# Fused transformer blocks with rotary attention and hi/lo split matmuls

A Trainium2 kernel in Tile, and a series of changes to it. Each change is traced through the code, then its result is given.

`Stream` loads weight items into four `rawp` slots, splits each into an `F32R` part `hi` and a residual `lo`, or folds an item of `w_ada` into an accumulator. `gemm` issues three matmuls per k-tile, column half of up to 512 columns and row half into PSUM, and calls `evac` for a column half as soon as that half's matmuls of the last item are traced. Between matmuls `gemm` calls `pump`, which advances the generator at the head of the deque `side`, so attention and set-up work is traced in between. The input projection runs in panels of k-tiles whose sums are added into the six `P` tiles. Tracked dependencies follow the order in which the code traces its reads and writes, and the large tiles share twelve slots of tag `b8`.

## The inputs

The reference program's inputs, by name, type and shape:

~~~text
x: float32 [1, 256, 2048]
c: float32 [1, 2048]
positions: int32 [1, 256]
w_ada: float32 [1, 2048, 12288]
b_ada: float32 [1, 12288]
g_pre_attn: float32 [1, 2048]
w_in: float32 [1, 2048, 6144]
g_out_a: float32 [1, 128]
lambda_q1: float32 [1, 64]
lambda_k1: float32 [1, 64]
lambda_q2: float32 [1, 64]
lambda_k2: float32 [1, 64]
g_subln_b: float32 [1, 128]
w_out: float32 [1, 2048, 2048]
g_post_attn: float32 [1, 2048]
g_pre_ffn: float32 [1, 2048]
w_gate: float32 [1, 2048, 5632]
w_up: float32 [1, 2048, 5632]
w_down: float32 [1, 5632, 2048]
g_post_ffn: float32 [1, 2048]
mem_2: float32 [1, 256, 2048]
positions_2: int32 [1, 256]
g_mix_2: float32 [1, 2048]
w_in_2: float32 [1, 2048, 5008]
g_cq_2: float32 [1, 512]
g_ckv_2: float32 [1, 256]
w_qb_2: float32 [1, 512, 1536]
w_kvb_2: float32 [1, 256, 2048]
w_out_2: float32 [1, 2048, 2048]
g_cross_2: float32 [1, 2048]
g_mem_2: float32 [1, 2048]
w_q_cross_2: float32 [1, 2048, 512]
w_k_cross_2: float32 [1, 2048, 512]
w_v_cross_2: float32 [1, 2048, 512]
w_o_cross_2: float32 [1, 512, 2048]
g_mlp_2: float32 [1, 2048]
w_up_2: float32 [1, 2048, 8192]
w_down_2: float32 [1, 8192, 2048]
g_final_2: float32 [2048]
~~~

## The kernel

This version passes the check below. Parts that the changes do not touch are left out, as marked.

~~~python
import math
from collections import deque
from contextlib import ExitStack, nullcontext
import numpy as np
import concourse.bass as bass
import concourse.tile as tile
from concourse import mybir
from concourse._compat import with_exitstack
F32 = mybir.dt.float32
F32R = mybir.dt.float32r
I32 = mybir.dt.int32
AF = mybir.ActivationFunctionType
ALU = mybir.AluOpType
AX = mybir.AxisListType
PSUM = bass.MemoryType.PSUM
D = 2048
OFF4 = 100
EPS = 1e-6
NEG = -1e30
LOW = -3e38
ADD, SUB, MUL, MAX, MIN = ALU.add, ALU.subtract, ALU.mult, ALU.max, ALU.min
def prio(tc, off):
    return tc.high_priority(off) if off else nullcontext()
class Item:
    def __init__(self, loads, nk, w, kts=None, fold=None):
        self.loads, self.nk, self.w, self.kts, self.fold = loads, nk, w, kts, fold
        self.raw = None
        self.parts = []
        if fold is None:
            per = max(1, 1024 // w)
            self.pieces = [list(range(a, min(a + per, nk))) for a in range(0, nk, per)]
        else:
            self.pieces = [None]
class Stream:
    def __init__(self, tc, rawp, hip, lop, bufs, ahead):
        self.tc, self.nc, self.rawp, self.hip, self.lop = tc, tc.nc, rawp, hip, lop
        self.items, self.flat = [], []
        self.loaded = self.split = self.held = 0
        self.bufs, self.ahead = bufs, ahead
    def add(self, item):
        item.pos = len(self.items)
        self.items.append(item)
        self.flat += [(item, i) for i in range(len(item.pieces))]
        item.last = len(self.flat) - 1
        return item
    def load(self):
        while self.held < self.bufs and self.loaded < len(self.items):
            it = self.items[self.loaded]
            self.loaded += 1
            self.held += 1
            it.raw = self.rawp.tile([128, it.nk, it.w], F32, name="raw")
            for dst, src in it.loads:
                self.nc.sync.dma_start(dst(it.raw), src)
    def upto(self, n):
        nc = self.nc
        self.load()
        while self.split < min(n, len(self.flat)):
            item, i = self.flat[self.split]
            if item.pos >= self.loaded:
                return
            self.split += 1
            if item.fold is not None:
                with prio(self.tc, -OFF4):
                    item.fold(item.raw)
                self.held -= 1
                self.load()
                continue
            ks = item.pieces[i]
            a, b = ks[0], ks[-1] + 1
            hi = self.hip.tile([128, b - a, item.w], F32R, name="hi")
            lo = self.lop.tile([128, b - a, item.w], F32R, name="lo")
            nc.scalar.copy(hi, item.raw[:, a:b])
            nc.vector.tensor_tensor(lo, item.raw[:, a:b], hi.bitcast(F32), op=SUB)
            for k in ks:
                item.parts.append((item.kts[k], hi[:, k - a], lo[:, k - a]))
            if i == len(item.pieces) - 1:
                self.held -= 1
                self.load()
    def use(self, item):
        self.upto(item.last + 1)
        assert len(item.parts) == item.nk
        self.upto(item.last + 1 + self.ahead)
        return item.parts
class Unit:
    def __init__(self, items, halves):
        self.items, self.halves = items, halves
@with_exitstack
def fused_blocks_kernel(ctx: ExitStack, tc: tile.TileContext, io, out):
    nc = tc.nc
    V, A, G, T = nc.vector, nc.scalar, nc.gpsimd, nc.tensor
    cst = ctx.enter_context(tc.tile_pool(name="cst", bufs=1))
    big = ctx.enter_context(tc.tile_pool(name="big", bufs=12))
    rawp = ctx.enter_context(tc.tile_pool(name="rawp", bufs=4))
    hip = ctx.enter_context(tc.tile_pool(name="hip", bufs=5))
    lop = ctx.enter_context(tc.tile_pool(name="lop", bufs=5))
    scr = ctx.enter_context(tc.tile_pool(name="scr", bufs=2))
    sml = ctx.enter_context(tc.tile_pool(name="sml", bufs=4))
    accp = ctx.enter_context(tc.tile_pool(name="accp", bufs=4, space=PSUM))
    mip = ctx.enter_context(tc.tile_pool(name="mip", bufs=4, space=PSUM))
    def b8(shape, name, dt=F32):
        return big.tile(shape, dt, name=name, tag="b8")
    def sc2(shape, name, dt=F32):
        return scr.tile(shape, dt, name=name, tag="s2", bufs=6)
    def sc1(shape, name):
        return scr.tile(shape, F32, name=name, tag="s1", bufs=7)
    def sm(n, name):
        return sml.tile([128, n], F32, name=name, tag="sm", bufs=24)
    def bank():
        return mip.tile([128, 512], F32, name="mi")
    S = Stream(tc, rawp, hip, lop, 4, 4)
    OFF1 = 200
    OFF2 = 200
    OFF3 = 200
    def wsrc(w, r0, nk, c0, n):
        return w[r0:r0 + 128 * nk, c0:c0 + n].rearrange("(k p) n -> p k n", p=128)
    def witem(w, kt0, nk, cols, kbase=0):
        wd = sum(n for _, n in cols)
        loads, o = [], 0
        for c0, n in cols:
            loads.append((lambda raw, o=o, n=n: raw[:, :, o:o + n], wsrc(w, kt0 * 128, nk, c0, n)))
            o += n
        return Item(loads, nk, wd, [kbase + kt0 + k for k in range(nk)])
    def unit(w, k0, k1, cols, between=None):
        wd = sum(n for _, n in cols)
        step = min(2 if wd > 512 else 4, k1 - k0)
        items = []
        for kt in range(k0, k1, step):
            items.append(S.add(witem(w, kt, min(step, k1 - kt), cols)))
            if between:
                for it in between.pop(0) if between else []:
                    S.add(it)
        halves = [(a, min(512, wd - a)) for a in range(0, wd, 512)]
        return Unit(items, halves)
    def spread(extra, n):
        q, r = divmod(len(extra), n)
        res, i = [], 0
        for j in range(n):
            m = q + (1 if j < r else 0)
            res.append(extra[i:i + m])
            i += m
        return res
    sil = cst.tile([128, 16], F32, name="sil")
    def folds(dests, n):
        st = {"acc": None, "left": 16 * len(dests)}
        items = []
        nk = min(8, 2048 // n)
        for d, c0 in enumerate(dests):
            for kt in range(0, 16, nk):
                m = min(nk, 16 - kt)
                def fold(raw, d=d, kt=kt, m=m):
                    if st["acc"] is None:
                        st["acc"] = b8([128, len(dests), n], "ada")
                    acc = st["acc"][:, d]
                    st["left"] -= m
                    for k in range(m):
                        s = sil[:, kt + k:kt + k + 1]
                        if kt + k == 0:
                            V.tensor_scalar(acc, raw[:, k], s, None, op0=MUL)
                        else:
                            V.scalar_tensor_tensor(acc, raw[:, k], s, acc, op0=MUL, op1=ADD)
                items.append(Item([(lambda raw: raw, wsrc(io["w_ada"], kt * 128, m, c0, n))], m, n, fold=fold))
        return st, items
    PANELS = (4, 6, 6)
    kp = [sum(PANELS[:p]) for p in range(len(PANELS) + 1)]
    last = len(PANELS) - 1
    pan = [folds([D + kp[p] * 128, kp[p] * 128], PANELS[p] * 128) for p in range(last + 1)]
    ada_gta, ada_scf, ada_shf, ada_gtf = (folds([i * D], D) for i in (2, 4, 3, 5))
    for it in pan[0][1]:
        S.add(it)
    u_in = []
    for p in range(last + 1):
        n = -(-PANELS[p] // 2)
        if p < last:
            ex = spread(pan[p + 1][1], 6 * n - 3) + [[]] * 3
        else:
            ex = spread(ada_gta[1], 6 * n)
        u_in.append([unit(io["w_in"], kp[p], kp[p + 1], [(u * 1024, 1024)], ex[u * n:u * n + n]) for u in range(6)])
    ex = spread(ada_scf[1] + ada_shf[1], 15) + [[]]
    u_out = [[unit(io["w_out"], 8 * h, 8 * h + 8, [(c * 1024, 1024)], ex[h * 8 + c * 4:h * 8 + c * 4 + 4])
              for c in range(2)] for h in range(2)]
    ffw = [(i * 1024, min(1024, 5632 - i * 1024)) for i in range(6)]
    u_gate, u_up, u_down = [], [], []
    def plan_down(w, i):
        k0 = i * 8
        k1 = k0 + ffw[i][1] // 128
        return [unit(w, k0, k1, [(c * 1024, 1024)]) for c in range(2)]
# ... lines 187 to 198 left out
    u2_v = unit(w2, 0, 16, [(2880, 1024)])
    u2_qb = [unit(io["w_qb_2"], 0, 4, [(c, min(1024, 1536 - c))]) for c in (0, 1024)]
    u2_kvb = [unit(io["w_kvb_2"], 0, 2, [(c * 1024, 1024)]) for c in range(2)]
    u2_out = {h: [unit(io["w_out_2"], 8 * h, 8 * h + 8, [(c * 1024, 1024)]) for c in range(2)] for h in (1, 0)}
# ... lines 203 to 211 left out
    u_down2.append([unit(io["w_down_2"], 56, 64, [(c * 1024, 1024)]) for c in range(2)])
    side = deque()
    def pump():
        while side:
            try:
                next(side[0])
                return
            except StopIteration:
                side.popleft()
    def drain(until=None):
        while side and (until is None or until in side):
            pump()
    debt = [0.0]
    def gemm(u, xh, xl, evac, rate=1.0, pre=None):
        ps = {}
        ni = len(u.items)
        for i, item in enumerate(u.items):
            parts = S.use(item)
            for c0, n in u.halves:
                for kt, wh, wl in parts:
                    first = kt == u.items[0].kts[0]
                    last = kt == u.items[-1].kts[-1]
                    for t in range(2):
                        if (c0, t) not in ps:
                            ps[c0, t] = accp.tile([128, 512], F32, name="acc")
                        p = ps[c0, t][:, :n]
                        T.matmul(p, xh(kt, t), wh[:, c0:c0 + n], start=first, stop=False)
                        T.matmul(p, xh(kt, t), wl[:, c0:c0 + n], start=False, stop=False)
                        T.matmul(p, xl(kt, t), wh[:, c0:c0 + n], start=False, stop=last)
                        debt[0] += rate
                        while debt[0] >= 1:
                            debt[0] -= 1
                            pump()
                if i == ni - 1:
                    for t in range(2):
                        evac(c0, n, t, ps[c0, t][:, :n])
            if pre and i in pre:
                pre[i]()
    CW = 128 + 3 * 384 + 96
    consts = cst.tile([128, CW], F32, name="consts")
# ... lines 252 to 267 left out
    ones = cst.tile([128, 128], F32, name="ones")
    G.memset(ones, 1.0)
    mhalf = cst.tile([128, 8], F32, name="mhalf")
    G.memset(mhalf, -0.5)
    def rstd_of(ss, n, width, name="rstd", pool=None):
        m = sm(n, name + "m")
        V.tensor_scalar(m, ss, 1.0 / width, EPS, op0=MUL, op1=ADD)
        r = pool.tile([128, n], F32, name=name) if pool else sm(n, name)
        G.tensor_tensor(r, m, mhalf[:, :n], op=ALU.pow)
        return r
    pt = bank()
    T.transpose(pt[:, :64], va, ident[:64, :64])
    ca = cst.tile([128, 64], F32, name="ca")
# ... lines 281 to 283 left out
    V.tensor_scalar(bsc, bsc, 1.0, None, op0=ADD)
    def square_sum(src, acc, junk=None):
        if junk is None:
            junk = sc2([128, 1024], "junk", mybir.dt.bfloat16)[:, :src.shape[-1]]
        A.activation(junk, src, AF.Square, accum_out=acc)
    ssx = sm(4, "ssx")
    for t in range(2):
        for j in range(2):
            square_sum(xs[t][:, j * 1024:(j + 1) * 1024], ssx[:, t * 2 + j:t * 2 + j + 1])
    ssx2 = sm(2, "ssx2")
    V.tensor_reduce(ssx2, ssx.rearrange("p (t j) -> p t j", t=2), axis=AX.X, op=ADD)
# ... lines 295 to 297 left out
    cb = cst.tile([128, 120], F32, name="cb")
    sincos = cst.tile([128, 2, 192], F32, name="sincos")
    neglam = cst.tile([128, 1], F32, name="neglam")
    def setup_rest():
# ... lines 302 to 341 left out
        yield
        V.tensor_tensor(neglam, ls[:, 1:2], ls[:, 0:1], op=SUB)
        V.tensor_scalar(neglam, neglam, -(0.8 - 0.6 * math.exp(-0.3 * 0)), None, op0=ADD)
    bscf, bshf, gpf = cb[:, 0:16], cb[:, 16:32], cb[:, 32:48]
    gmix, gcross, gmem, gmlp = (cb[:, 48 + 16 * i:64 + 16 * i] for i in range(4))
    gcq, gckv = cb[:, 112:116], cb[:, 116:118]
    gouta, gsub = cb[:, 118:119], cb[:, 119:120]
    def columns(st, d, n):
        assert st["left"] == 0
        ps = bank()
        for j in range(n):
            T.matmul(ps[:, j:j + 1], st["acc"][:, d, j * 128:(j + 1) * 128], ones[:, 0:1], start=True, stop=True)
        return ps
    P = [b8([128, 2, 1024], f"p{u}") for u in range(6)]
    def mod_parts(hi, lo, src, kts, gs, bs):
        for i in range(0, len(kts), 2):
            ps = bank()
            m = min(2, len(kts) - i)
            for j in range(m):
                kt = kts[i + j]
                for t in range(2):
                    T.transpose(ps[:, j * 256 + t * 128:j * 256 + (t + 1) * 128],
                                src[t][:, kt * 128:(kt + 1) * 128], ident)
            tm = sc2([128, 2, 256], "tm")
            for j in range(m):
                A.activation(tm[:, j], ps[:, j * 256:(j + 1) * 256], AF.Identity,
                             scale=gs(i + j), bias=bs(i + j))
            A.copy(hi[:, i:i + m], tm[:, :m])
            V.tensor_tensor(lo[:, i:i + m], tm[:, :m], hi[:, i:i + m].bitcast(F32), op=SUB)
    def gain_parts(hi, lo, ps, w, g):
        A.activation(hi, ps, AF.Copy, scale=g)
        V.scalar_tensor_tensor(lo, ps, g, hi.bitcast(F32), op0=MUL, op1=SUB)
    hpan = {}
    def panel(p):
        n, k = PANELS[p], kp[p]
        st = pan[p][0]
        ps = columns(st, 0, n)
        gs = sm(n, "gs")
        bs = sm(n, "bs")
        V.tensor_tensor(gs, ps[:, 0:n], bsc[:, k:k + n], op=ADD)
        V.tensor_tensor(gs, gs, gpa[:, k:k + n], op=MUL)
        ps = columns(st, 1, n)
        V.tensor_tensor(bs, ps[:, 0:n], bsh[:, k:k + n], op=ADD)
        if n <= 4:
            h = b8([128, 2, n, 256], "hpan", F32R)
            hi, lo = h[:, 0], h[:, 1]
        else:
            hi, lo = (b8([128, n, 256], "hpan", F32R) for _ in range(2))
        mod_parts(hi, lo, xs, [k + i for i in range(n)], lambda i: gs[:, i:i + 1], lambda i: bs[:, i:i + 1])
        hpan[p] = hi, lo
    S.upto(len(pan[0][1]))
    panel(0)
    side.append(setup_rest())
    def rope_ops(views, tab, t0, w, n):
        off, step = tab
        cs = sincos[:, 0, off:off + w * step:step][:, None, :].to_broadcast([128, n, w])
        sn = sincos[:, 1, off:off + w * step:step][:, None, :].to_broadcast([128, n, w])
        for a, b in views:
            t1 = sc2([128, n, w], "rt1")
            t2 = sc2([128, n, w], "rt2")
            G.tensor_tensor(t1, b, sn, op=MUL)
            G.tensor_tensor(t2, a, sn, op=MUL)
            V.tensor_tensor(a, a, cs, op=MUL)
            V.tensor_tensor(b, b, cs, op=MUL)
            V.tensor_tensor(a, a, t1, op=SUB)
            V.tensor_tensor(b, b, t2, op=ADD)
    def heads(ap, e, rot, off=0, h0=0, h1=None):
        v = ap.rearrange("p (h e) -> p h e", e=e)
        if h1 is not None:
            v = v[:, h0:h1]
        return v[:, :, off:off + rot // 2], v[:, :, off + rot // 2:off + rot]
    def softmax(ps, bias, scale, den, tag="u"):
        u = sc1([128, 384], tag)
        m = sm(2, "mx")
        for t, (a, b) in enumerate(((0, 128), (128, 384))):
            V.tensor_tensor_reduce(u[:, a:b], ps[:, a:b], bias[:, a:b], 1.0, LOW, ADD, MAX, m[:, t:t + 1])
        V.tensor_scalar(m, m, -scale, None, op0=MUL)
        for t, (a, b) in enumerate(((0, 128), (128, 384))):
            A.activation(u[:, a:b], u[:, a:b], AF.Exp, bias=m[:, t:t + 1], scale=scale, accum_out=den[:, t:t + 1])
        return u
    def p_transpose(u):
        ps = bank()
        for j in range(3):
            T.transpose(ps[:, j * 128:(j + 1) * 128], u[:, j * 128:(j + 1) * 128], ident)
        pT = sc1([128, 384], "pT")
        A.copy(pT, ps[:, :384])
        return pT
    def pv(pT, v0, v1):
        ps = bank()
        T.matmul(ps[:, 0:128], pT[:, 0:128], v0, start=True, stop=True)
        T.matmul(ps[:, 128:256], pT[:, 128:256], v0, start=True, stop=False)
        T.matmul(ps[:, 128:256], pT[:, 256:384], v1, start=False, stop=True)
        return ps
    def pipeline(n, stages, lag=(0, 1, 3, 4)):
        st = [dict() for _ in range(n)]
        for tick in range(n + lag[-1]):
            for s in reversed(range(len(stages))):
                h = tick - lag[s]
                if 0 <= h < n:
                    r = stages[s](h, st[h])
                    if r is not None:
                        yield from r
                    yield
    def norm_out(ps, den, dst):
        rd = sm(2, "rd")
        V.reciprocal(rd, den)
        ss = sm(2, "ssh")
        for t in range(2):
            jk = sc1([128, 128], "jk2")
            A.activation(jk, ps[:, t * 128:(t + 1) * 128], AF.Square, scale=rd[:, t:t + 1], accum_out=ss[:, t:t + 1])
        rs = rstd_of(ss, 2, 128, "rsh")
        G.tensor_tensor(rs, rs, rd, op=MUL)
        for t in range(2):
            A.activation(dst[t], ps[:, t * 128:(t + 1) * 128], AF.Copy, scale=rs[:, t:t + 1])
    def plain_out(ps, den, dst):
        rd = sm(2, "rd")
        V.reciprocal(rd, den)
        for t in range(2):
            A.activation(dst[t], ps[:, t * 128:(t + 1) * 128], AF.Copy, scale=rd[:, t:t + 1])
    def score2(ps, qT, kT, start=True, stop=True):
        T.matmul(ps[:, 0:128], qT[:, 0:128], kT[:, 0:128], start=start, stop=stop)
        T.matmul(ps[:, 128:384], qT[:, 128:256], kT[:, 0:256], start=start, stop=stop)
    def tr_pair(srcs):
        ps = bank()
        for j, s in enumerate(srcs):
            T.transpose(ps[:, j * 128:(j + 1) * 128], s, ident)
        return ps
    def rope_a():
        for t in range(2):
            for pp in P[0:2]:
                for hh in range(0, 8, 4):
                    rope_ops([heads(pp[:, t], 128, 128, 0, hh, hh + 4)], (t * 64, 1), t, 64, 4)
                    yield
    def attn_a():
        qa, ka, va_ = P[0], P[1], P[2]
        sc = 128 ** -0.5
        def s0(h, st):
            c = slice(h * 128, (h + 1) * 128)
            ps = tr_pair([qa[:, 0, c], qa[:, 1, c], ka[:, 0, c], ka[:, 1, c]])
            st["qk"] = sc2([128, 512], "qk")
            A.copy(st["qk"], ps)
        def s1(h, st):
            ps = bank()
            score2(ps, st["qk"][:, 0:256], st["qk"][:, 256:512])
            st["den"] = sm(2, "den")
            st["u"] = softmax(ps, b_dil, sc, st["den"])
        def s2(h, st):
            st["pT"] = p_transpose(st["u"])
        def s3(h, st):
            c = slice(h * 128, (h + 1) * 128)
            ps = pv(st["pT"], va_[:, 0, c], va_[:, 1, c])
            norm_out(ps, st["den"], [qa[:, t, c] for t in range(2)])
        yield from pipeline(8, [s0, s1, s2, s3])
    def rope_b():
        for t in range(2):
            for pp in P[3:5]:
                for hh in range(0, 16, 8):
                    rope_ops([heads(pp[:, t], 64, 64, 0, hh, hh + 8)], (t * 64, 2), t, 32, 8)
                    yield
    def attn_b():
        qb, kb, vb_ = P[3], P[4], P[5]
        sc = 64 ** -0.5
        pair = {}
        def s0(h, st):
            if h % 2:
                return
            for nm, src in (("q", qb), ("k", kb)):
                ps = tr_pair([src[:, t, m * 512 + h * 64:m * 512 + h * 64 + 128] for m in range(2) for t in range(2)])
                pair[nm, h // 2] = sc2([128, 2, 256], "pr" + nm)
                A.copy(pair[nm, h // 2], ps)
        def s1(h, st):
            r = slice((h % 2) * 64, (h % 2) * 64 + 64)
            q, k = pair["q", h // 2], pair["k", h // 2]
            den = sm(4, "den2").rearrange("p (m t) -> p m t", m=2)
            us = []
            for m in range(2):
                ps = bank()
                score2(ps, q[r, m], k[r, m])
                us.append(softmax(ps, b_cau, sc, den[:, m]))
            cc = sm(2, "cc")
            V.reciprocal(cc, den[:, 1])
            V.scalar_tensor_tensor(cc, den[:, 0], neglam, cc, op0=MUL, op1=MUL)
            for t, (a, b) in enumerate(((0, 128), (128, 384))):
                V.scalar_tensor_tensor(us[0][:, a:b], us[1][:, a:b], cc[:, t:t + 1], us[0][:, a:b],
                                       op0=MUL, op1=ADD)
            st["u"], st["den"] = us[0], den[:, 0]
        def s2(h, st):
            st["pT"] = p_transpose(st["u"])
        def s3(h, st):
            c = slice(h * 128, (h + 1) * 128)
            ps = pv(st["pT"], vb_[:, 0, c], vb_[:, 1, c])
            o = (h % 2) * 512 + (h // 2) * 128
            norm_out(ps, st["den"], [qb[:, t, o:o + 128] for t in range(2)])
        yield from pipeline(8, [s0, s1, s2, s3])
    def mix_parts(srcs, g, hi, lo):
        for h in range(0, 8, 2):
            ps = tr_pair([srcs(h + j, t) for j in range(2) for t in range(2)])
            if g is None:
                A.copy(hi[:, h:h + 2].rearrange("p a b -> p (a b)"), ps)
                V.tensor_tensor(lo[:, h:h + 2].rearrange("p a b -> p (a b)"), ps,
                                hi[:, h:h + 2].rearrange("p a b -> p (a b)").bitcast(F32), op=SUB)
            else:
                gain_parts(hi[:, h:h + 2].rearrange("p a b -> p (a b)"), lo[:, h:h + 2].rearrange("p a b -> p (a b)"),
                           ps, 512, g)
            yield
    def lh(hi, lo, k0=0):
        return (lambda kt, t: hi[:, kt - k0, t * 128:(t + 1) * 128],
                lambda kt, t: lo[:, kt - k0, t * 128:(t + 1) * 128])
    ga, gb = attn_a(), attn_b()
    for p in range(last + 1):
        for u in range(6):
            def evac(c0, n, t, ps, u=u, p=p):
                dst = P[u][:, t, c0:c0 + n]
                if p == 0:
                    A.copy(dst, ps)
                else:
                    V.tensor_tensor(dst, ps, dst, op=ADD)
            pre = {0: (lambda p=p: panel(p + 1))} if (u == 5 and p < last) else None
            if p == last and u == 2:
                side.append(rope_a())
            if p == last and u == 3:
                side.append(ga)
            if p == last and u == 5:
                side.append(rope_b())
            gemm(u_in[p][u], *lh(*hpan[p], kp[p]), evac, pre=pre)
    drain()
    mxA = [b8([128, 8, 256], f"mxA{i}", F32R) for i in range(2)]
    for _ in mix_parts(lambda h, t: P[0][:, t, h * 128:(h + 1) * 128], gouta, *mxA):
        pass
    side.append(gb)
    y = [b8([128, D], f"y{t}") for t in range(2)]
    xh, xl = lh(*mxA)
    for c in range(2):
        def evac(c0, n, t, ps, c=c):
            A.copy(y[t][:, c * 1024 + c0:c * 1024 + c0 + n], ps)
        gemm(u_out[0][c], xh, xl, evac)
    drain()
    mxB = [b8([128, 8, 256], f"mxB{i}", F32R) for i in range(2)]
    for _ in mix_parts(lambda h, t: P[3][:, t, (h % 2) * 512 + (h // 2) * 128:(h % 2) * 512 + (h // 2) * 128 + 128],
                       gsub, *mxB):
        pass
    x = [b8([128, D], f"x{t}") for t in range(2)]
    for t in range(2):
        G.dma_start(x[t], io["x"][0, t * 128:(t + 1) * 128])
    def bcast_gate(st, c0, row_g, name):
        assert st["left"] == 0
        g = b8([128, D], name)
        G.dma_start(g, row_g.to_broadcast([128, D]))
        acc = st["acc"]
        acc = acc[:, 0]
        for j in range(4):
            br = sc2([1, 512], "brow")
            G.dma_start(br, io["b_ada"][:, c0 + j * 512:c0 + (j + 1) * 512])
            a = acc[0:1, j * 512:(j + 1) * 512]
            V.tensor_tensor(a, a, br, op=ADD)
        yield
        for j in range(4):
            ps = bank()
            T.matmul(ps, ones, acc[:, j * 512:(j + 1) * 512], start=True, stop=True)
            V.tensor_tensor(g[:, j * 512:(j + 1) * 512], ps, g[:, j * 512:(j + 1) * 512], op=MUL)
            yield
        st["g"] = g
    side.append(bcast_gate(ada_gta[0], 2 * D, io["g_post_attn"], "gta"))
    sso = sml.tile([128, 2, 4], F32, name="sso", bufs=1)
    xh, xl = lh(*mxB, 8)
    for c in range(2):
        def evac(c0, n, t, ps, c=c):
            a = c * 1024 + c0
            with prio(tc, OFF2):
                V.tensor_tensor(y[t][:, a:a + n], ps, y[t][:, a:a + n], op=ADD)
                square_sum(y[t][:, a:a + n], sso[:, t, a // 512:a // 512 + 1])
                V.tensor_tensor(y[t][:, a:a + n], y[t][:, a:a + n], ada_gta[0]["g"][:, a:a + n], op=MUL)
        gemm(u_out[1][c], xh, xl, evac)
    drain()
    def post_norm(ssq, yy):
        s2 = sm(2, "pns")
        V.tensor_reduce(s2, ssq, axis=AX.X, op=ADD)
        r = rstd_of(s2, 2, D, "rpn")
        ssn = sm(4, "ssn").rearrange("p (m t) -> p m t", m=2)
        for j in range(2):
            for t in range(2):
                c = slice(j * 1024, (j + 1) * 1024)
                V.scalar_tensor_tensor(x[t][:, c], yy[t][:, c], r[:, t:t + 1], x[t][:, c], op0=MUL, op1=ADD)
                square_sum(x[t][:, c], ssn[:, t, j:j + 1])
        s3 = sm(2, "pns3")
        V.tensor_reduce(s3, ssn, axis=AX.X, op=ADD)
        return rstd_of(s3, 2, D, "rpn2", pool=cst)
    def ffn_prep(hT):
        r2 = post_norm(sso, y)
        yield
        for j in range(2):
            c = slice(j * 1024, (j + 1) * 1024)
            A.activation(y[0][:, c], x[0][:, c], AF.Copy, scale=r2[:, 0:1])
            V.tensor_scalar(y[1][:, c], x[1][:, c], r2[:, 1:2], None, op0=MUL)
        yield
        gs = sml.tile([128, 16], F32, name="gsf", bufs=1)
        bs = sml.tile([128, 16], F32, name="bsf", bufs=1)
        ps = columns(ada_scf[0], 0, 16)
        V.tensor_tensor(gs, ps[:, :16], bscf, op=ADD)
        V.tensor_tensor(gs, gs, gpf, op=MUL)
        ps = columns(ada_shf[0], 0, 16)
        V.tensor_tensor(bs, ps[:, :16], bshf, op=ADD)
        yield
        for i in range(0, 16, 2):
            mod_parts(hT[0][i // 8][:, i % 8:i % 8 + 2], hT[1][i // 8][:, i % 8:i % 8 + 2], y, [i, i + 1],
                      lambda j, i=i: gs[:, i + j:i + j + 1], lambda j, i=i: bs[:, i + j:i + j + 1])
            yield
    def lh2(hT):
        return (lambda kt, t: hT[0][kt // 8][:, kt % 8, t * 128:(t + 1) * 128],
                lambda kt, t: hT[1][kt // 8][:, kt % 8, t * 128:(t + 1) * 128])
    def new_hT(name):
        return [[b8([128, 8, 256], f"{name}{i}{j}", F32R) for j in range(2)] for i in range(2)]
    hT = new_hT("hf")
    with prio(tc, OFF1):
        for _ in ffn_prep(hT):
            pass
    z = [b8([128, D], f"z{t}") for t in range(2)]
    ssz = sml.tile([128, 2, 4], F32, name="ssz", bufs=1)
    hx, hl_ = lh2(hT)
    gh = {}
    hid = {}
    def hid_parts(i, nk):
        hid[i] = [b8([128, 8, 256], f"hid{j}", F32R) for j in range(2)]
        for k in range(0, nk, 2):
            ps = tr_pair([gh[i][:, t, (k + j) * 128:(k + j + 1) * 128] for j in range(2) for t in range(2)])
            h = hid[i][0][:, k:k + 2].rearrange("p a b -> p (a b)")
            A.copy(h, ps)
            V.tensor_tensor(hid[i][1][:, k:k + 2].rearrange("p a b -> p (a b)"), ps, h.bitcast(F32), op=SUB)
            yield
    def down(units, i, evac_of):
        xh, xl = lh(hid[i][0], hid[i][1], i * 8)
        for c in range(2):
            gemm(units[c], xh, xl, evac_of(c))
    def z_evac(i):
        def of(c):
            def evac(c0, n, t, ps):
                a = c * 1024 + c0
                dst = z[t][:, a:a + n]
                if i == 0:
                    A.copy(dst, ps)
                else:
                    V.tensor_tensor(dst, ps, dst, op=ADD)
                if i == 5:
                    square_sum(dst, ssz[:, t, a // 512:a // 512 + 1])
                    V.tensor_tensor(dst, dst, ada_gtf[0]["g"][:, a:a + n], op=MUL)
            return evac
        return of
    for i, (f0, fn) in enumerate(ffw):
        gh[i] = b8([128, 2, 1024], "gh")
        def evac(c0, n, t, ps, i=i):
            A.activation(gh[i][:, t, c0:c0 + n], ps, AF.Silu)
        gemm(u_gate[i], hx, hl_, evac)
        drain()
        if i:
            down(u_down[i - 1], i - 1, z_evac(i - 1))
        def evac(c0, n, t, ps, i=i):
            d = gh[i][:, t, c0:c0 + n]
            V.tensor_tensor(d, ps, d, op=MUL)
        gemm(u_up[i], hx, hl_, evac)
        side.append(hid_parts(i, fn // 128))
    drain()
    for _ in bcast_gate(ada_gtf[0], 5 * D, io["g_post_ffn"], "gtf"):
        pass
    down(u_down[5], 5, z_evac(5))
    with prio(tc, OFF3):
        r2x = post_norm(ssz, z)
    def x_parts(hT, g):
        for i in range(0, 16, 2):
            ps = tr_pair([x[t][:, (i + j) * 128:(i + j + 1) * 128] for j in range(2) for t in range(2)])
            for j in range(2):
                k = i + j
                gain_parts(hT[0][k // 8][:, k % 8], hT[1][k // 8][:, k % 8], ps[:, j * 256:(j + 1) * 256], 256,
                           g[:, k:k + 1])
            yield
    hT = new_hT("h2")
    with prio(tc, OFF3):
        for _ in x_parts(hT, gmix):
            pass
    hx, hl_ = lh2(hT)
    def proj_evac(dst):
        def evac(c0, n, t, ps):
            A.activation(dst[:, t, c0:c0 + n], ps, AF.Copy, scale=r2x[:, t:t + 1])
        return evac
    cq = b8([128, 2, 1024], "cq")
    gemm(u2_c, hx, hl_, proj_evac(cq))
    qi = b8([128, 2, 1024], "qi")
    T2 = 128
    cT = [b8([128, 6, 256], f"cT{j}", F32R) for j in range(2)]
    rc = sml.tile([128, 2, 2], F32, name="rc", bufs=1)
    kkT = sc2([128, 512], "kkT")
    krT, kiT = kkT[:, 0:256], kkT[:, 256:512]
    sco = sc1([128, 384], "sco")
    wi = sml.tile([128, 2, 16], F32, name="wi", bufs=1)
    def c_prep():
        ss = sm(4, "ssc").rearrange("p (m t) -> p m t", m=2)
        for t in range(2):
            square_sum(cq[:, t, 0:512], ss[:, 0, t:t + 1])
            square_sum(cq[:, t, 512:768], ss[:, 1, t:t + 1])
        for i, wd in enumerate((512, 256)):
            m = sm(2, "mm")
# ... lines 742 to 744 left out
        for i in range(0, 6, 2):
            ps = tr_pair([cq[:, t, (i + j) * 128:(i + j + 1) * 128] for j in range(2) for t in range(2)])
            for j in range(2):
                k = i + j
                g = gcq[:, k:k + 1] if k < 4 else gckv[:, k - 4:k - 3]
                gain_parts(cT[0][:, k], cT[1][:, k], ps[:, j * 256:(j + 1) * 256], 256, g)
            yield
# ... lines 752 to 761 left out
        ps = tr_pair([kd[:, t, a] for a in range(2) for t in range(2)])
        A.copy(krT, ps[:, 0:256])
        A.copy(kiT, ps[:, 256:512])
        yield
    side.append(c_prep())
    gemm(u2_qi, hx, hl_, proj_evac(qi))
    drain()
    def indexer():
        for t in range(2):
# ... lines 771 to 773 left out
        for h in range(0, 16, 4):
            qT = sc2([128, 2, 256], "qiT")
            ps = tr_pair([qi[:, t, (h // 2 + j) * 128:(h // 2 + j + 1) * 128] for j in range(2) for t in range(2)])
            A.copy(qT.rearrange("p a b -> p (a b)"), ps)
            yield
            for j in range(4):
# ... lines 780 to 784 left out
                for t, (a, b) in enumerate(cols):
                    w = wi[:, t, h + j:h + j + 1]
                    if h + j == 0:
                        V.tensor_scalar(sco[:, a:b], rl[:, a:b], w, None, op0=MUL)
                    else:
                        V.scalar_tensor_tensor(sco[:, a:b], rl[:, a:b], w, sco[:, a:b], op0=MUL, op1=ADD)
                if j % 2:
# ... lines 792 to 801 left out
        yield
    side.append(indexer())
    qd = b8([128, 2, 1024], "qd")
    gemm(u2_q, hx, hl_, proj_evac(qd))
    kdd = b8([128, 2, 1024], "kdd")
    gemm(u2_k, hx, hl_, proj_evac(kdd))
    drain()
    def dsa_rope():
        for t in range(2):
            for pp in (qd, kdd):
                rope_ops([heads(pp[:, t], 128, 32)], (T2 + t * 32, 2), t, 16, 8)
                yield
    side.append(dsa_rope())
    vd = b8([128, 2, 1024], "vd")
    gemm(u2_v, hx, hl_, proj_evac(vd))
    drain()
    def qb_evac(base):
        def evac(c0, n, t, ps):
            a = base + c0
            for j in range(2):
                lo_, hi_ = max(a, j * 768), min(a + n, (j + 1) * 768)
                if lo_ < hi_:
                    A.activation(qm[j][:, t, lo_ - j * 768:hi_ - j * 768], ps[:, lo_ - a:hi_ - a], AF.Copy,
                                 scale=rc[:, 0, t:t + 1])
        return evac
    def dsa():
        sc = 128 ** -0.5
        def s0(h, st):
            c = slice(h * 128, (h + 1) * 128)
            ps = tr_pair([qd[:, 0, c], qd[:, 1, c], kdd[:, 0, c], kdd[:, 1, c]])
            st["qk"] = sc2([128, 512], "qk")
            A.copy(st["qk"], ps)
        def s1(h, st):
            ps = bank()
            score2(ps, st["qk"][:, 0:256], st["qk"][:, 256:512])
            st["den"] = sm(2, "den")
            st["u"] = softmax(ps, sco, sc, st["den"])
        def s2(h, st):
            st["pT"] = p_transpose(st["u"])
        def s3(h, st):
            c = slice(h * 128, (h + 1) * 128)
            ps = pv(st["pT"], vd[:, 0, c], vd[:, 1, c])
            plain_out(ps, st["den"], [qd[:, t, c] for t in range(2)])
# ... lines 845 to 853 left out
        def evac(c0, n, t, ps, c=c):
            A.activation(kv[c][:, t, c0:c0 + n], ps, AF.Copy, scale=rc[:, 1, t:t + 1])
# ... lines 856 to 873 left out
        def s0(h, st):
            q = qm[h // 4][:, :, (h % 4) * 192:(h % 4) * 192 + 128]
            k = kv[h // 4][:, :, (h % 4) * 256:(h % 4) * 256 + 128]
            ps = tr_pair([q[:, 0], q[:, 1], k[:, 0], k[:, 1]])
            st["qk"] = sc2([128, 512], "qk")
            A.copy(st["qk"], ps)
        def s1(h, st):
            ps = bank()
            r = slice((h % 2) * 64, (h % 2) * 64 + 64)
            qk = st["qk"]
            T.matmul(ps[:, 0:128], qk[:, 0:128], qk[:, 256:384], start=True, stop=False)
            T.matmul(ps[:, 0:128], qrT[r, h // 2, 0:128], krT[r, 0:128], start=False, stop=True)
            T.matmul(ps[:, 128:384], qk[:, 128:256], qk[:, 256:512], start=True, stop=False)
            T.matmul(ps[:, 128:384], qrT[r, h // 2, 128:256], krT[r], start=False, stop=True)
            st["den"] = sm(2, "den")
            st["u"] = softmax(ps, b_chk, sc, st["den"])
        def s2(h, st):
            st["pT"] = p_transpose(st["u"])
        def s3(h, st):
            v = kv[h // 4][:, :, (h % 4) * 256 + 128:(h % 4) * 256 + 256]
            ps = pv(st["pT"], v[:, 0], v[:, 1])
            plain_out(ps, st["den"], [qm[h // 4][:, t, (h % 4) * 192:(h % 4) * 192 + 128] for t in range(2)])
        yield from pipeline(8, [s0, s1, s2, s3])
    def x_evac(c):
        def evac(c0, n, t, ps):
            a = c * 1024 + c0
            V.tensor_tensor(x[t][:, a:a + n], ps, x[t][:, a:a + n], op=ADD)
        return evac
# ... lines 902 to 911 left out
    def x_stats_evac(c, ssq):
        def evac(c0, n, t, ps):
            a = c * 1024 + c0
            V.tensor_tensor(x[t][:, a:a + n], ps, x[t][:, a:a + n], op=ADD)
            square_sum(x[t][:, a:a + n], ssq[:, t, a // 512:a // 512 + 1])
        return evac
    def rstd4(ssq, name):
        s2 = sm(2, "r4")
        V.tensor_reduce(s2, ssq, axis=AX.X, op=ADD)
        return rstd_of(s2, 2, D, name, pool=cst)
    memT = [[b8([128, 8, 256], f"mem{i}{j}", F32R) for j in range(2)] for i in range(2)]
    ssm4 = sml.tile([128, 4], F32, name="ssm4", bufs=1)
    rmem = sml.tile([128, 2], F32, name="rmem", bufs=1)
# ... lines 925 to 944 left out
    ssc = sml.tile([128, 2, 4], F32, name="ssc4", bufs=1)
# ... lines 946 to 955 left out
    def evac(c0, n, t, ps):
        A.activation(vm[:, t], ps, AF.Copy, scale=rmem[:, t:t + 1])
# ... lines 958 to 960 left out
    def km_parts():
        for hh in range(0, 4, 2):
            ps = tr_pair([vm[:, t, (hh + j) * 128:(hh + j + 1) * 128] for j in range(2) for t in range(2)])
            V.tensor_copy(kmT[:, hh:hh + 2].rearrange("p a b -> p (a b)"), ps)
            yield
# ... lines 966 to 968 left out
    def evac(c0, n, t, ps):
        A.activation(xq[:, t, c0:c0 + n], ps, AF.Copy, scale=rcx[:, t:t + 1])
# ... lines 971 to 974 left out
        def s0(h, st):
            c = slice(h * 128, (h + 1) * 128)
            ps = bank()
            for t in range(2):
                T.transpose(ps[:, t * 128:(t + 1) * 128], xq[:, t, c], ident)
            st["q"] = sc2([128, 256], "qk")
            A.copy(st["q"], ps[:, :256])
# ... lines 982 to 994 left out
        def s2(h, st):
            ps = tr_pair([st["u"][:, t, k * 128:(k + 1) * 128] for t in range(2) for k in range(2)])
            st["pT"] = sc2([128, 512], "xpT")
            V.tensor_copy(st["pT"], ps)
        def s3(h, st):
            c = slice(h * 128, (h + 1) * 128)
            ps = bank()
            for t in range(2):
                for k in range(2):
                    T.matmul(ps[:, t * 128:(t + 1) * 128], st["pT"][:, (t * 2 + k) * 128:(t * 2 + k + 1) * 128],
                             vm[:, k, c], start=(k == 0), stop=(k == 1))
            plain_out(ps, st["den"], [xq[:, t, c] for t in range(2)])
        yield from pipeline(4, [s0, s1, s2, s3], (0, 1, 2, 6))
    side.append(cross())
    def evac(c0, n, t, ps):
        A.activation(vm[:, t], ps, AF.Copy, scale=rmem[:, t:t + 1])
# ... lines 1011 to 1018 left out
    ssm = sml.tile([128, 2, 4], F32, name="ssm", bufs=1)
# ... lines 1020 to 1026 left out
    ssf = sml.tile([128, 2, 4], F32, name="ssf", bufs=1)
# ... lines 1028 to 1031 left out
        def evac(c0, n, t, ps, i=i):
            d = gh[i][:, t, c0:c0 + n]
            A.activation(d, ps, AF.Relu, scale=rmx[:, t:t + 1])
            G.tensor_tensor(d, d, d, op=MUL)
# ... lines 1036 to 1066 left out
def kernel(**inputs):
# ... lines 1068 to 1093 left out
    io = {n: nc.dram_tensor(n, v.shape, _mybir.dt.from_np(v.dtype), kind="ExternalInput").ap()
          for n, v in arrays.items()}
    out = nc.dram_tensor("out", (1, 256, D), F32, kind="ExternalOutput").ap()
# ... lines 1097 to 1101 left out
~~~

## The check

Each version is built for the chip and then run in the instruction-level simulator with its race detector on. The run must end, and the outputs must be finite and agree with the reference within bounds. A version can fail by a data race (a PSUM bank conflict among them), a semaphore race, a deadlock, NaN or inf, wrong values, a read of memory that it has not written, or a refusal by the build. The simulator fills memory that was never written with NaN and refuses most reads of bytes that still belong to an earlier tile. Tile gives a tile its slot at its first write; tiles of one tag take their slots in the order in which the code first writes them, while other ready work may be reordered; a deadlock over slots is found when the kernel is built.

## Change 1, to the kernel above

~~~diff
--- before.py
+++ after.py
@@ -1,6 +1,6 @@
 import math
 from collections import deque
-from contextlib import ExitStack, nullcontext
+from contextlib import ExitStack
 import numpy as np
 import concourse.bass as bass
 import concourse.tile as tile
@@ -14,13 +14,10 @@
 AX = mybir.AxisListType
 PSUM = bass.MemoryType.PSUM
 D = 2048
-OFF4 = 100
 EPS = 1e-6
 NEG = -1e30
 LOW = -3e38
 ADD, SUB, MUL, MAX, MIN = ALU.add, ALU.subtract, ALU.mult, ALU.max, ALU.min
-def prio(tc, off):
-    return tc.high_priority(off) if off else nullcontext()
 class Item:
     def __init__(self, loads, nk, w, kts=None, fold=None):
         self.loads, self.nk, self.w, self.kts, self.fold = loads, nk, w, kts, fold
@@ -33,7 +30,7 @@
             self.pieces = [None]
 class Stream:
     def __init__(self, tc, rawp, hip, lop, bufs, ahead):
-        self.tc, self.nc, self.rawp, self.hip, self.lop = tc, tc.nc, rawp, hip, lop
+        self.nc, self.rawp, self.hip, self.lop = tc.nc, rawp, hip, lop
         self.items, self.flat = [], []
         self.loaded = self.split = self.held = 0
         self.bufs, self.ahead = bufs, ahead
@@ -60,8 +57,7 @@
                 return
             self.split += 1
             if item.fold is not None:
-                with prio(self.tc, -OFF4):
-                    item.fold(item.raw)
+                item.fold(item.raw)
                 self.held -= 1
                 self.load()
                 continue
@@ -108,9 +104,6 @@
     def bank():
         return mip.tile([128, 512], F32, name="mi")
     S = Stream(tc, rawp, hip, lop, 4, 4)
-    OFF1 = 200
-    OFF2 = 200
-    OFF3 = 200
     def wsrc(w, r0, nk, c0, n):
         return w[r0:r0 + 128 * nk, c0:c0 + n].rearrange("(k p) n -> p k n", p=128)
     def witem(w, kt0, nk, cols, kbase=0):
@@ -160,7 +153,7 @@
                             V.scalar_tensor_tensor(acc, raw[:, k], s, acc, op0=MUL, op1=ADD)
                 items.append(Item([(lambda raw: raw, wsrc(io["w_ada"], kt * 128, m, c0, n))], m, n, fold=fold))
         return st, items
-    PANELS = (4, 6, 6)
+    PANELS = (4, 4, 4, 4)
     kp = [sum(PANELS[:p]) for p in range(len(PANELS) + 1)]
     last = len(PANELS) - 1
     pan = [folds([D + kp[p] * 128, kp[p] * 128], PANELS[p] * 128) for p in range(last + 1)]
@@ -466,14 +459,13 @@
         for j, s in enumerate(srcs):
             T.transpose(ps[:, j * 128:(j + 1) * 128], s, ident)
         return ps
-    def rope_a():
-        for t in range(2):
-            for pp in P[0:2]:
+    def attn_a():
+        qa, ka, va_ = P[0], P[1], P[2]
+        for t in range(2):
+            for pp in (qa, ka):
                 for hh in range(0, 8, 4):
                     rope_ops([heads(pp[:, t], 128, 128, 0, hh, hh + 4)], (t * 64, 1), t, 64, 4)
                     yield
-    def attn_a():
-        qa, ka, va_ = P[0], P[1], P[2]
         sc = 128 ** -0.5
         def s0(h, st):
             c = slice(h * 128, (h + 1) * 128)
@@ -492,14 +484,13 @@
             ps = pv(st["pT"], va_[:, 0, c], va_[:, 1, c])
             norm_out(ps, st["den"], [qa[:, t, c] for t in range(2)])
         yield from pipeline(8, [s0, s1, s2, s3])
-    def rope_b():
-        for t in range(2):
-            for pp in P[3:5]:
+    def attn_b():
+        qb, kb, vb_ = P[3], P[4], P[5]
+        for t in range(2):
+            for pp in (qb, kb):
                 for hh in range(0, 16, 8):
                     rope_ops([heads(pp[:, t], 64, 64, 0, hh, hh + 8)], (t * 64, 2), t, 32, 8)
                     yield
-    def attn_b():
-        qb, kb, vb_ = P[3], P[4], P[5]
         sc = 64 ** -0.5
         pair = {}
         def s0(h, st):
@@ -558,13 +549,9 @@
                     V.tensor_tensor(dst, ps, dst, op=ADD)
             pre = {0: (lambda p=p: panel(p + 1))} if (u == 5 and p < last) else None
             if p == last and u == 2:
-                side.append(rope_a())
-            if p == last and u == 3:
                 side.append(ga)
-            if p == last and u == 5:
-                side.append(rope_b())
             gemm(u_in[p][u], *lh(*hpan[p], kp[p]), evac, pre=pre)
-    drain()
+    drain(ga)
     mxA = [b8([128, 8, 256], f"mxA{i}", F32R) for i in range(2)]
     for _ in mix_parts(lambda h, t: P[0][:, t, h * 128:(h + 1) * 128], gouta, *mxA):
         pass
@@ -607,10 +594,9 @@
     for c in range(2):
         def evac(c0, n, t, ps, c=c):
             a = c * 1024 + c0
-            with prio(tc, OFF2):
-                V.tensor_tensor(y[t][:, a:a + n], ps, y[t][:, a:a + n], op=ADD)
-                square_sum(y[t][:, a:a + n], sso[:, t, a // 512:a // 512 + 1])
-                V.tensor_tensor(y[t][:, a:a + n], y[t][:, a:a + n], ada_gta[0]["g"][:, a:a + n], op=MUL)
+            V.tensor_tensor(y[t][:, a:a + n], ps, y[t][:, a:a + n], op=ADD)
+            square_sum(y[t][:, a:a + n], sso[:, t, a // 512:a // 512 + 1])
+            V.tensor_tensor(y[t][:, a:a + n], y[t][:, a:a + n], ada_gta[0]["g"][:, a:a + n], op=MUL)
         gemm(u_out[1][c], xh, xl, evac)
     drain()
     def post_norm(ssq, yy):
@@ -652,9 +638,8 @@
     def new_hT(name):
         return [[b8([128, 8, 256], f"{name}{i}{j}", F32R) for j in range(2)] for i in range(2)]
     hT = new_hT("hf")
-    with prio(tc, OFF1):
-        for _ in ffn_prep(hT):
-            pass
+    for _ in ffn_prep(hT):
+        pass
     z = [b8([128, D], f"z{t}") for t in range(2)]
     ssz = sml.tile([128, 2, 4], F32, name="ssz", bufs=1)
     hx, hl_ = lh2(hT)
@@ -703,8 +688,7 @@
     for _ in bcast_gate(ada_gtf[0], 5 * D, io["g_post_ffn"], "gtf"):
         pass
     down(u_down[5], 5, z_evac(5))
-    with prio(tc, OFF3):
-        r2x = post_norm(ssz, z)
+    r2x = post_norm(ssz, z)
     def x_parts(hT, g):
         for i in range(0, 16, 2):
             ps = tr_pair([x[t][:, (i + j) * 128:(i + j + 1) * 128] for j in range(2) for t in range(2)])
@@ -714,9 +698,8 @@
                            g[:, k:k + 1])
             yield
     hT = new_hT("h2")
-    with prio(tc, OFF3):
-        for _ in x_parts(hT, gmix):
-            pass
+    for _ in x_parts(hT, gmix):
+        pass
     hx, hl_ = lh2(hT)
     def proj_evac(dst):
         def evac(c0, n, t, ps):
~~~

The change splits `w_in` into four panels of four k-tiles, moves the rotations into `attn_a` and `attn_b`, queues `ga` at `u == 2`, and removes every `prio` block. Two things are to be checked: whether `P[2]` holds its last panel's sum before `s3` of `attn_a` reads `va_`, and whether each panel's folds reach `left == 0` before `columns` reads them.

`gemm` pumps once per k-tile, half and `t`. With four k-tiles the last panel's `u == 2` pumps 4 × 2 × 2 = 16 times, and the second half of `P[2]` is evacuated after pump 16. `ga`, appended just before, yields 8 times in its rotations and 1 + 2 + 2 + 3 = 8 times in ticks 0 to 3 of `pipeline`. `s3` of head 0 therefore needs a 17th pump, which belongs to `u == 3`. Its read of `va_` is traced after the adds into both halves, and the tracked dependency orders it behind them. `P[0]` and `P[1]` were complete before the rotations began.

Each panel's `folds` starts with `left` at 32 and makes 8 items with `m` equal to 4. `S.upto(len(pan[0][1]))` runs the first eight before `panel(0)`. For a later panel, `spread` puts one fold after each of the first eight of twelve weight items. `panel(p + 1)` runs after the eleventh, whose `S.use` has passed every earlier entry, so `left == 0` holds. A panel of four k-tiles takes one `hpan` tile of `b8` where one of six takes two, so a change of panels needs fewer slots than in the kernel above. Without `prio` the order among ready work changes, while tracked dependencies and the order of first writes in a tag still follow the code.

Verdict: it passes the check.

Result: the version passed the check.

## Change 2, on top of change 1

~~~diff
--- before.py
+++ after.py
@@ -349,18 +349,17 @@
     def mod_parts(hi, lo, src, kts, gs, bs):
         for i in range(0, len(kts), 2):
             ps = bank()
-            m = min(2, len(kts) - i)
-            for j in range(m):
+            for j in range(2):
                 kt = kts[i + j]
                 for t in range(2):
                     T.transpose(ps[:, j * 256 + t * 128:j * 256 + (t + 1) * 128],
                                 src[t][:, kt * 128:(kt + 1) * 128], ident)
             tm = sc2([128, 2, 256], "tm")
-            for j in range(m):
+            for j in range(2):
                 A.activation(tm[:, j], ps[:, j * 256:(j + 1) * 256], AF.Identity,
                              scale=gs(i + j), bias=bs(i + j))
-            A.copy(hi[:, i:i + m], tm[:, :m])
-            V.tensor_tensor(lo[:, i:i + m], tm[:, :m], hi[:, i:i + m].bitcast(F32), op=SUB)
+            V.tensor_copy(hi[:, i:i + 2], tm)
+            V.tensor_tensor(lo[:, i:i + 2], tm, hi[:, i:i + 2].bitcast(F32), op=SUB)
     def gain_parts(hi, lo, ps, w, g):
         A.activation(hi, ps, AF.Copy, scale=g)
         V.scalar_tensor_tensor(lo, ps, g, hi.bitcast(F32), op0=MUL, op1=SUB)
~~~

The change makes `mod_parts` always handle two k-tiles per pass and writes `hi` with `V.tensor_copy` instead of `A.copy`. Two things are to be checked: whether every `kts` list passed to `mod_parts` has an even length, and whether `hi` as written by the Vector engine is a valid `F32R` operand whose residual against `tm` is what `lo` holds.

The printed callers of `mod_parts` are `panel` and `ffn_prep`. `panel` passes `[k + i for i in range(n)]` with `n` equal to 4 in the version it starts from, and `ffn_prep` passes `[i, i + 1]`. The lengths are 4 and 2, so `m` was 2 on every pass and `kts[i + j]` stays inside the list. Two k-tiles fill 2 × 256 = 512 columns, one PSUM bank, and all of `tm` is written before it is read.

`lo` is an `F32R` tile that `V.tensor_tensor` already fills, here and in `upto`, so the Vector engine stores this type in both paths. The Trainium skill's page "VectorE: DVE Perf Modes" gives that engine FP32 arithmetic inside. `V.tensor_copy` reads `tm` after both activations and writes `hi[:, i:i + 2]`, and the subtraction reads the stored bits through `.bitcast(F32)`. The tracked dependency orders the two Vector instructions. `lo` is thus the residual of the very `hi` that the matmuls use, and the two parts still sum to `tm` up to the rounding of `lo`.

Verdict: it passes the check.

Result: the version passed the check.

## Change 3, on top of change 1

~~~diff
--- before.py
+++ after.py
@@ -1,6 +1,6 @@
 import math
 from collections import deque
-from contextlib import ExitStack
+from contextlib import ExitStack, nullcontext
 import numpy as np
 import concourse.bass as bass
 import concourse.tile as tile
@@ -14,6 +14,7 @@
 AX = mybir.AxisListType
 PSUM = bass.MemoryType.PSUM
 D = 2048
+OFF4 = 100
 EPS = 1e-6
 NEG = -1e30
 LOW = -3e38
@@ -153,7 +154,7 @@
                             V.scalar_tensor_tensor(acc, raw[:, k], s, acc, op0=MUL, op1=ADD)
                 items.append(Item([(lambda raw: raw, wsrc(io["w_ada"], kt * 128, m, c0, n))], m, n, fold=fold))
         return st, items
-    PANELS = (4, 4, 4, 4)
+    PANELS = (4, 6, 6)
     kp = [sum(PANELS[:p]) for p in range(len(PANELS) + 1)]
     last = len(PANELS) - 1
     pan = [folds([D + kp[p] * 128, kp[p] * 128], PANELS[p] * 128) for p in range(last + 1)]
~~~

The change sets `PANELS` back to `(4, 6, 6)`, imports `nullcontext` and defines `OFF4`, while `ga` is still queued at `u == 2` with its rotations inside. Two things are to be checked: whether the evacuation of the last panel into `P[2]` precedes the first read of `va_` by `s3` in `attn_a`, and whether each panel's folds are complete when `panel` calls `columns`.

`side.append(ga)` stands before `gemm` at `u == 2`. The last panel has six k-tiles in three items, and `gemm` pumps 8 times per item. In the third item the first half takes pumps 17 to 20, and only then does `evac` add into columns 0 to 511 of `P[2]`. The earlier units pump 288 times with `setup_rest()` as the only entry ahead; most of its body is left out, and it is taken to have ended.

`attn_a` yields after each of its 8 `rope_ops` calls. Then `pipeline` with lags `(0, 1, 3, 4)` runs 1, 2, 2 and 3 stages in ticks 0 to 3, which end with pump 16. Tick 4 starts with `s3` of head 0 in pump 17. It reads `va_` columns 0 to 127 before the add is traced, so tracking makes the add wait for the read. Head 0 gets the sum of ten k-tiles out of sixteen.

The folds hold: a 768-wide panel has 16 items of `m` equal to 2 against `left` of 32, all placed before `u == 5`. The wrong head still flows through `mix_parts` into `y`.

Verdict: it gives wrong values.

Result: the version gave wrong values.

~~~text
output 0 (1, 256, 2048): relative error 7.107e-01 (under 2e-2 is asked for); farthest at (0, 231, 1690): -15.988645553588867 for 23.89835548400879
~~~
